# A change to a kernel

A Trainium2 kernel in raw Bass. Each change is traced through the code before it is run; then its result is given, and at the end why.

## The inputs

From the reference program:

~~~python
D_MODEL = 1024
BATCH = 1
SEQ = 512
DEPTH = 1
GLA_HEADS = 4
GLA_DK = 128
GLA_DV = 256
GLA_KW = GLA_HEADS * GLA_DK
GLA_VW = GLA_HEADS * GLA_DV
GATE_RANK = 16
GATE_NORMALIZER = 16.0
GLA_CHUNK = 64
CONV_WIDTH = 1024
CONV_GROUPS = 8
CONV_K = 3
PLE_DIM = 256
EPS = 1e-6
SPLITS = [GLA_KW, GLA_KW, GLA_VW, GLA_VW, GATE_RANK,
          CONV_WIDTH, CONV_WIDTH, CONV_WIDTH, CONV_WIDTH,
          D_MODEL, D_MODEL]
IN_COLS = sum(SPLITS)
MLSTM_HEADS = 4
MLSTM_DH = 128
MLSTM_W = MLSTM_HEADS * MLSTM_DH
MLSTM_CHUNK = 128
CONV_W = 5
N_MGATES = 4 * MLSTM_HEADS
DIFF_HEADS = 4
DIFF_DH = 64
DIFF_DV = 2 * DIFF_DH
DIFF_QK_W = DIFF_HEADS * 2 * DIFF_DH
DIFF_W = DIFF_HEADS * DIFF_DV
Q_BLOCK = 128
OFF_MQ = 0
OFF_MK = OFF_MQ + MLSTM_W
OFF_MV = OFF_MK + MLSTM_W
OFF_MO = OFF_MV + MLSTM_W
OFF_MG = OFF_MO + MLSTM_W
OFF_DQ = OFF_MG + N_MGATES
OFF_DK = OFF_DQ + DIFF_QK_W
OFF_DV = OFF_DK + DIFF_QK_W
OFF_GATE = OFF_DV + DIFF_W
N_BRANCH = 2
N_EXPERTS = 16
def setup_inputs(seed=0):
    out = dict(first_inputs(seed))
    for name, value in second_inputs(seed + 1).items():
        if name != "x":
            out[name + "_2"] = value
    return out
def setup_inputs(seed=0):
    import zlib
    import numpy as np
    out = dict(_drawn_inputs(seed))
    spreads = {}
    factors = {'b_merge': 8.0,
     'b_gk': 8.0,
     'gla_norm_g': 2.814,
     'norm_ple_g': 4.002,
     'norm_mix_g_2': 4.399,
     'conv_b_2': 63.433,
     'mlstm_norm_g_2': 24.998,
     'diff_norm_g_2': 8.0,
     'norm_ffn_g_2': 5.709,
     'norm_f_g_2': 31.003}
    for name, (base, spread) in spreads.items():
        noise = np.random.default_rng([zlib.crc32(name.encode()), seed]).standard_normal(out[name].shape)
        drawn = base * np.exp(spread * noise) if base else spread * noise
        out[name] = __import__('jax').numpy.asarray(drawn.astype(out[name].dtype))
    for name, factor in factors.items():
        out[name] = (out[name] * factor).astype(out[name].dtype)
    return out
~~~

## The kernel

This version passes the check below. Parts that the changes do not touch are left out, as marked.

~~~python
import math
from contextlib import ExitStack
import concourse.bass as bass
from concourse import mybir
F32 = mybir.dt.float32
F32R = mybir.dt.float32r
I32 = mybir.dt.int32
ALU = mybir.AluOpType
ACT = mybir.ActivationFunctionType
AX = mybir.AxisListType.X
P = 128
S = 512
TT = S // P
D = 1024
# ... lines 15 to 27 left out
NH, DDH, DDV = 4, 64, 128
LAM_INIT = 0.8 - 0.6 * math.exp(-0.3 * 0)
NE, CAP, FF = 16, 64, 2048
# ... lines 31 to 76 left out
        self.name, self.i, self.nk, self.bank, self.k0 = name, i, nk, bank, k0
# ... lines 78 to 92 left out
    def columns(name, i, w, off, bank=None):
# ... lines 94 to 100 left out
    def halves(name, w, banks=(None,)):
# ... lines 102 to 172 left out
    when, at = [], -1
# ... lines 174 to 180 left out
        at = max(at, -1 if n < SLOTS else want, free)
# ... lines 182 to 200 left out
class Steps:
    def __init__(self, sem, names, rounds=1):
        self.base = 0
        if isinstance(sem, Steps):
            self.base, sem = sem.base + sem.rounds * len(sem.names), sem.sem
        self.sem, self.names, self.rounds, self.next = sem, list(names), rounds, 0
        self.index = {n: k for k, n in enumerate(self.names)}
        assert len(self.index) == len(self.names)
    def done(self, instruction, name):
        assert self.next < len(self.names) * self.rounds, name
        want = self.names[self.next % len(self.names)]
        assert want == name, (name, want)
        self.next += 1
        instruction.then_inc(self.sem, 1)
    def count(self, name, i=0):
        return self.base + i * len(self.names) + (self.index[name] + 1)
def kernel_program(nc, xT_in, pT_in, table, tri_in, gla_mask_in, rstm_in, negm_in, m01_in, dist_in, tiles_in,
                   wgk_in, gkw_in, mgw_in, selg_in, diff_lam_2, w_router_2, experts_in, norm_f_g_2, x3_store, rows_store, out):
    ctx = ExitStack()
    with ctx:
        base = (nc.sbuf_base + 31) // 32 * 32
        def at(name, shape, kb, dt=F32):
            n = 4
            for d in shape[1:]:
                n *= d
            kb += 16 if kb >= 192 else 0
            assert base + kb * KB + n <= nc.sbuf_usable_end, (name, kb, n)
            return nc.alloc_sbuf_tensor_at(name, shape, dt, offset=base + int(kb * KB))
        def sem(name):
            return ctx.enter_context(nc.semaphore(name))
# ... lines 231 to 294 left out
        dgf = at("dgf", [P, TT, P], 200.5)
        rf = at("rf", [P, S], 202.5)
# ... lines 297 to 338 left out
        ring_a = at("ring_a", [P, RING_A + LATE, FF], 80)
        ring_b = at("ring_b", [P, RING_B, FF], 0)
        x2 = at("x2", [P, TT, D], 64)
# ... lines 342 to 348 stand in the diff
        selm = at("selm", [P, 32], 206.125)
        lg = at("lg", [P, TT, NE], 206.25)
        aff = at("aff", [P, TT, NE], 206.5)
        pos = at("pos", [P, TT, NE], 206.75)
        esm = at("esm", [P, 64], 207)
# ... lines 354 to 372 left out
        pickg = at("pickg", [P, TT, 2, CAP], 197.5)
        hid = at("hid", [P, 2, S], 201.5)
# ... lines 375 to 380 stand in the diff
        ident = at("ident", [P, P], 192)
        ones = at("ones", [P, P], 192.5)
        vec = at("vec", [P, NVEC], 193)
        eps = at("eps", [P, 1], 193.625)
        warm = at("warm", [P, 1], 193.6875)
        gf2 = at("gf2", [P, KD], 193.75)
        sm = at("sm", [P, 64], 194)
        dsm = at("dsm", [P, 64], 194.25)
# ... lines 389 to 394 stand in the diff
        def glog(i):
            return glog_b[:, i, :] if i < 2 else glog_a[:, (0, 4, 5, 1, 2, 3)[i - 2], :]
# ... lines 397 to 409 left out
        set_pool = Steps(sem("constants"), ["eps", "ones", "reset1", "reset"])
        set_act = Steps(sem("setup_act"), ["warm", "root"])
        set_dve = Steps(sem("setup_dve"), ["gf2", "gks", "mgs"])
        u_act = Steps(sem("mix_act"), [f"hi{k}" for k in range(KD)] + [f"sq{k}" for k in range(KD)] + ["root"])
        u_dve = Steps(sem("mix_dve"), [f"lo{k}" for k in range(KD)] + [f"sum{k}" for k in range(5, KD)] + ["sum", "R"])
        u_pool = Steps(sem("mix_pool"), [f"sum{k}" for k in range(1, 4)])
        u_pe = Steps(sem("mix_pe"), ["sum"])
# ... lines 417 to 421 left out
        gk_dve = Steps(sem("gate_dve"), [f"min{h}" for h in range(GH)]
                       + [f"{a}{h}" for h in range(GH) for a in ("sum", "scan")])
# ... lines 424 to 431 left out
        ss_act = Steps(sem("gla_squares"), [f"ss{h}" for h in range(GH)] + ["root"], 4)
        rs_dve = Steps(sem("gla_rstd"), ["rstd"], 4)
# ... lines 434 to 445 left out
        o1_pool = Steps(u_pool, [f"sum{k}" for k in range(1, KD)])
        p_act = Steps(sem("p_act"), ["hi0", "hi1"])
        p_dve = Steps(sem("p_dve"), ["lo0", "lo1"])
        r_one = Steps(sem("ple_sum"), ["sum", "R"])
        pr_act = Steps(sem("ple_root"), ["root"])
        pr_dve = Steps(sem("ple_rstd"), ["rstd", "dg", "R"])
# ... lines 452 to 454 left out
        f_one = Steps(sem("final_sum"), ["sum", "gates", "R"])
        fn_act = Steps(pr_act, ["root"])
        fn_dve = Steps(pr_dve, ["ma", "mb", "v", "rstd", "dg", "R", "gates"])
# ... lines 458 to 470 left out
        r_dve = Steps(gk_dve, ["f", "lf", "bf", "bb", "c", "mf", "mb", "g0", "g1", "l0", "l1", "am",
                                        "mo0", "mo1", "mi", "mi0", "mi1", "s0", "s1", "gm", "mt", "a1", "a2",
                                        "a3", "spd"])
        r_act = Steps(gk_act, ["bias", "abs", "exp", "ln", "sp", "nm", "e1", "e2", "e3", "cols0", "cols1", "spb"])
# ... lines 475 to 492 left out
        f_ag = Steps(o1_dve, [f"ag{m}" for m in range(MH * TT)] + ["rstd"])
        f_act = Steps(dc_act, ["root", "sig"])
# ... lines 495 to 505 left out
        d_a = Steps(l_cs, ["rec", "rl", "p", "a"], 16)
# ... lines 507 to 509 left out
        d_q = Steps(ss_act, ["q0", "q1", "q2", "q3", "root"], 4)
        d_r = Steps(l_arg, ["rstd"], 4)
# ... lines 512 to 520 left out
        s_rw = sem("router_in")
        s_tri = sem("triangle_in")
        s_g = sem("gain_in")
# ... lines 524 to 530 stand in the diff
        s_ring = [sem(f"ring_in{s}") for s in range(RING + EXTRA + 1)]
        s_used = sem("ring_used")
        x_pe = Steps(sem("gather_pe"), ["gather", "xgTa", "xgT"], 16)
        x_act = Steps(sem("gather_act"), ["xga", "xg"], 16)
        x_dve = Steps(sem("gather_dve"), [f"picks{t}" for t in range(TT)] + ["pick", "xea", "xe"], 16)
# ... lines 536 to 548 stand in the diff
            return dsm[:, c:c + width]
        def state_chunks(d):
            return list(range(TT)) if d == 0 else list(range(TT))[::-1]
        def mrow(h, d):
            return 32 * d + h
        def turn(name, i, first, count):
            k = SLOT.get((name, i), -1) - first
            return k if SLOT.get((name, i)) is not None and 0 <= k < count else None
# ... lines 557 to 592 left out
        def _(sp):
# ... lines 594 to 598 left out
            def load_weights(first, last):
                for m in range(first, last):
                    g, n = MOVES[m]
                    if g == ONCE:
                        sp.wait_ge(t_pe.sem, t_pe.count("thrT"))
# ... lines 604 to 646 left out
            for i, row in enumerate((2, 0, 1)):
                stage_done(sp, "out2", 2 * i + 3)
                load_weights(RING_A + row, RING_A + row + 1)
                load_weights(RING_A + row + 3, RING_A + row + 4)
            sp.wait_ge(t_pe.sem, t_pe.count("x3"))
# ... lines 652 to 658 stand in the diff
                sp.dma_start(out[0, t * P:(t + 1) * P, :], fin[:, t, :]).then_inc(s_store[t % 2], 16)
            for t in range(2):
                sp.wait_ge(s_store[t], 32)
        @block.gpsimd
        def _(pool):
            set_pool.done(pool.memset(eps[:, :], EPS), "eps")
# ... lines 665 to 668 left out
            for k in range(1, 4):
                pool.wait_ge(u_act.sem, u_act.count(f"sq{k}"))
                if k > 1:
                    pool.wait_ge(u_pool.sem, u_pool.count(f"sum{k - 1}"))
                a = xsq[:, 0, :] if k == 1 else xacc[:, :]
                u_pool.done(pool.tensor_tensor(xacc[:, :], a, xsq[:, k, :], ALU.add), f"sum{k}")
            for k in range(1, KD):
                pool.wait_ge(o1_act.sem, o1_act.count(f"sq{k}"))
                if k > 1:
                    pool.wait_ge(o1_pool.sem, o1_pool.count(f"sum{k - 1}"))
                a = psq[:, 0, :] if k == 1 else pacc[:, :]
                o1_pool.done(pool.tensor_tensor(pacc[:, :], a, psq[:, k % 2, :], ALU.add), f"sum{k}")
# ... lines 681 to 707 left out
            t_pool.done(pool.memset(rwg[:, :, :], 0.0), "zero")
# ... lines 709 to 715 left out
            t_pool.done(pool.iota(iot[:, :], pattern=[[1, CAP]], base=1, channel_multiplier=0,
                                  allow_small_or_imprecise_dtypes=True), "iota")
# ... lines 718 to 724 stand in the diff
                            f"y{t}")
        @block.scalar
        def _(act):
            act.dma_start(vec[:, :], table[:, P:P + NVEC]).then_inc(s_vec, 16)
            act.dma_start(ident[:, :], table[:, 0:P]).then_inc(s_table, 16)
            act.wait_ge(set_pool.sem, set_pool.count("eps"))
            set_act.done(act.activation(warm[:, :], eps[:, :], ACT.Copy), "warm")
# ... lines 732 to 739 left out
            def evict(gr):
# ... lines 741 to 755 left out
                elif name in ("ga", "gc"):
# ... lines 757 to 759 left out
                    read1(gr, scr[c][:, 0:S], ACT.Sigmoid, bias=vcol("merge", 8 * c + i))
# ... lines 761 to 763 left out
                elif name == "out":
                    read_done(act, "out", i)
                    o1_act.done(act.activation(g_hi[:, i, :], x1[:, i, :], ACT.Copy, scale=vcol("ple", i)), f"hi{i}")
                    if i >= 3:
                        act.wait_ge(o1_pool.sem, o1_pool.count(f"sum{i - 2}"))
# ... lines 769 to 852 left out
            def normed(i):
                act.wait_ge(rs_dve.sem, rs_dve.count("rstd", i))
# ... lines 855 to 875 left out
            def gate_rows():
                act.wait_ge(r_dve.sem, r_dve.count("s1"))
# ... lines 878 to 933 left out
            def biases(h):
# ... lines 935 to 939 left out
                d_al.done(act.activation(alih[:, :], alibi[:, :], ACT.Copy,
                                         scale=-(2.0 ** (-8 * (h + 1) / NH)) * DDH ** 0.5), "al")
            def attention(k):
# ... lines 943 to 954 left out
                if k >= 4 and (k - 4) % TT == TT - 1:
                    h = (k - 4) // TT
                    act.wait_ge(d_r.sem, d_r.count("rstd", h))
                    for c in range(TT):
                        d_od.done(act.activation(od[:, c, :], ps[:, 5 + h % 2, c * P:(c + 1) * P], ACT.Copy,
                                                 scale=dsm[:, 48 + c:49 + c]), f"o{c}")
# ... lines 961 to 973 left out
            def route_square(k):
                if k == 0:
                    act.wait_ge(do_lo.sem, do_lo.count("lo", NH - 1))
                elif k == 4:
                    act.wait_ge(t_pe.sem, t_pe.count("partA"))
                read_done(act, "out2", k)
                t_act.done(act.activation(rsq[:, k % 4, :], xT[:, k, :], ACT.Square), f"sq{k}")
            def chain(name, i):
# ... lines 982 to 999 left out
                elif (name, i) == ("proj", 4):
                    act.wait_ge(r_one.sem, r_one.count("sum"))
# ... lines 1002 to 1052 left out
            for k in range(KD):
                act.wait_ge(s_xk[k // 2], 16)
                u_act.done(act.activation(u_hi[:, k, :], x_in[:, k, :], ACT.Copy, scale=vcol("mix", k)), f"hi{k}")
# ... lines 1056 to 1062 left out
            act.wait_ge(u_pe.sem, u_pe.count("sum"))
            act.wait_ge(set_pool.sem, set_pool.count("eps"))
            u_act.done(act.activation(R[:, :], ps[:, 7, :], ACT.Sqrt, bias=eps[:, :], scale=1.0 / D), "root")
            for gr in STREAM:
# ... lines 1067 to 1079 left out
                    k = gr.i
                    act.wait_ge(s_p, 16)
                    p_act.done(act.activation(pT_hi[:, k, :], pT_raw[:, k, :], ACT.Copy), f"hi{k}")
# ... lines 1083 to 1090 stand in the diff
            for t, b in enumerate((0, 4, 6, 0)):
                act.wait_ge(t_pe.sem, t_pe.count(f"x{t}"))
                t_act.done(act.activation(x2[:, t, :].rearrange("p (d c) -> p d c", d=2), ps[:, b:b + 2, :], ACT.Copy), f"x{t}")
            act.wait_ge(s_tri, 16)
            t_act.done(act.activation(tri_r[:, :], tri_raw[:, :], ACT.Copy), "tri")
            t_act.done(act.activation(ones_r[:, :], ones[:, :], ACT.Copy), "ones")
# ... lines 1097 to 1101 left out
            for e in range(NE - 1):
                used(act, e, 7)
                for q in range(2):
                    e_act.done(act.activation(hid[:, q, :], ps[:, q, :], ACT.Silu), f"s{q}")
                gathered(e + 1)
                act.wait_ge(e_pe.sem, e_pe.count("hT", e))
                e_act.done(act.activation(hidT[:, 0, :, :], ps[:, 6, :], ACT.Copy), "hT0")
                act.wait_ge(e_pe.sem, e_pe.count("place", e))
                e_act.done(act.activation(place[:, :], ps[:, 5, :], ACT.Copy), "place")
                used(act, e, 23)
                e_act.done(act.activation(ye[:, :], ps[:, 4, :], ACT.Copy), "ye")
            used(act, NE - 1, 7)
            for q in range(2):
                last_act.done(act.activation(hid[:, q, :], ps[:, q, :], ACT.Silu), f"s{q}")
            act.dma_start(gbc[:, :], norm_f_g_2.partition_broadcast(P)).then_inc(s_g, 16)
# ... lines 1117 to 1129 stand in the diff
                        z_act.done(act.activation(zsq[:, t, :], acc[:, t, 0:S], ACT.Square, accum_out=esm[:, 16 + t:17 + t]),
                                   f"l{t}")
            act.wait_ge(z_dve.sem, z_dve.count("bias"))
            for t, b in enumerate((6, 7, 0, 1)):
                if t != 2:
                    act.wait_ge(last_pe.sem, last_pe.count(f"r{t}"))
                    half = ps[:, b, :]
                else:
                    act.wait_ge(z_dve.sem, z_dve.count(f"all{t}"))
                    half = acc[:, t, S:D]
                z_act.done(act.activation(zsq[:, TT + t, :], half, ACT.Square, accum_out=esm[:, 24 + t:25 + t]), f"r{t}")
# ... lines 1141 to 1147 stand in the diff
        def _(dve):
            def split1(n):
# ... lines 1150 to 1156 left out
            def low(out, value, high):
                return dve.tensor_tensor(out, value, high.bitcast(F32), ALU.subtract)
            def evict(gr):
# ... lines 1160 to 1189 left out
                elif name == "zc":
# ... lines 1191 to 1197 left out
                    cv_dve.done(low(yc_lo[:, i, :], y[:, 0:S], yc_hi[:, i, :]), "lo")
                    dve.wait_ge(cv_dve.sem, cv_dve.count("lo", i))
                elif name in ("ya", "yc"):
# ... lines 1201 to 1204 left out
                    if c:
# ... lines 1206 to 1209 left out
                        me_dve.done(low(e_lo[:, i, :], scr[3][:, 0:S], e_hi[:, i, :]), "lo")
# ... lines 1211 to 1220 left out
                elif name == "gate":
                    if i == 0:
                        dve.wait_ge(pr_act.sem, pr_act.count("root"))
# ... lines 1224 to 1280 left out
                elif name == "out2":
# ... lines 1282 to 1285 left out
                    if i == KD - 1:
                        dve.wait_ge(t_pe.sem, t_pe.count("partB"))
                        t_dve.done(dve.tensor_copy(lpart[:, :], ps[:, 2, :]), "part")
# ... lines 1289 to 1297 left out
            def log_gates():
# ... lines 1299 to 1302 left out
                for h in range(GH):
# ... lines 1304 to 1306 left out
                    dve.wait_ge(gk_dve.sem, gk_dve.count(f"sum{h}"))
# ... lines 1308 to 1340 left out
                a_dve.done(dve.copy_predicated(scoresT[:, :, :], gla_mask[:, :, :], tiles4(ps[:, 6, :])), "at")
# ... lines 1342 to 1351 left out
            def root(i):
                dve.wait_ge(ss_act.sem, ss_act.count("root", i))
# ... lines 1354 to 1369 left out
            def link(steps, ins, name):
                steps.done(ins, name)
                dve.wait_ge(steps.sem, steps.count(name))
# ... lines 1373 to 1377 left out
            def gate_forget():
                dve.wait_ge(r_act.sem, r_act.count("bias"))
# ... lines 1380 to 1406 left out
                link(r_dve, dve.tensor_tensor(sp_, g_, mi, ALU.add), "s0")
                link(r_dve, dve.tensor_tensor(sp_, sp_, mo, ALU.subtract), "s1")
# ... lines 1409 to 1422 left out
            def final_norm():
                dve.wait_ge(f_one.sem, f_one.count("sum"))
# ... lines 1425 to 1429 left out
                dve.wait_ge(fn_act.sem, fn_act.count("root"))
# ... lines 1431 to 1517 left out
            def mlstm_scale():
                dve.wait_ge(f_act.sem, f_act.count("root"))
# ... lines 1520 to 1545 left out
            def attention(k):
                if k >= 4 and (k - 4) % TT == TT - 1:
                    h = (k - 4) // TT
                    dve.wait_ge(d_q.sem, d_q.count("root", h))
                    d_r.done(dve.reciprocal(dsm[:, 48:52], dsm[:, 44:48]), "rstd")
                if k < ND:
# ... lines 1552 to 1557 left out
                    bias = alih[:, (TT - 1 - q) * P:(TT - 1 - q) * P + S]
# ... lines 1559 to 1563 left out
                if 0 <= k - 1 < ND:
# ... lines 1565 to 1567 left out
                    dve.wait_ge(d_a.sem, d_a.count("rec", n))
# ... lines 1569 to 1583 left out
            def chain(name, i):
# ... lines 1585 to 1633 left out
                elif (name, i) == ("ub", 3):
                    dve.wait_ge(t_pe.sem, t_pe.count("rf"))
                    link(t_dve, dve.tensor_copy(rf[:, :], ps[:, 2, :]), "rf")
# ... lines 1637 to 1653 left out
            def part(k):
# ... lines 1655 to 1673 left out
            for k in range(5, KD):
                dve.wait_ge(u_act.sem, u_act.count(f"sq{k}"))
                if k > 5:
                    dve.wait_ge(u_dve.sem, u_dve.count(f"sum{k - 1}"))
                u_dve.done(dve.tensor_tensor(xsq[:, 4, :], xsq[:, 4, :], xsq[:, k, :], ALU.add), f"sum{k}")
            for n in pre[3:]:
                if n == pre[4]:
                    dve.wait_ge(u_pool.sem, u_pool.count("sum3"))
                    dve.wait_ge(u_dve.sem, u_dve.count(f"sum{KD - 1}"))
                    u_dve.done(dve.tensor_tensor(xacc[:, :], xacc[:, :], xsq[:, 4, :], ALU.add), "sum")
                split1(n)
            dve.wait_ge(s_table, 16)
            dve.wait_ge(u_pe.sem, u_pe.count("sum"))
            dve.wait_ge(u_act.sem, u_act.count("root"))
            u_dve.done(dve.reciprocal(R[:, :], R[:, :]), "R")
            dve.wait_ge(u_dve.sem, u_dve.count("R"))
            for gr in STREAM:
# ... lines 1691 to 1703 left out
                if gr.name in ("q", "k"):
                    k = gr.g
                    part(k)
                    dve.wait_ge(h_act.sem, h_act.count(f"hi{k}"))
                    h_dve.done(low(n_lo[:, k, :], scr[2 + k % 2][:, 0:S], n_hi[:, k, :]), f"lo{k}")
# ... lines 1709 to 1711 left out
                if gr.name == "out" and gr.i < 2:
                    k = gr.i
                    dve.wait_ge(p_act.sem, p_act.count(f"hi{k}"))
                    p_dve.done(low(pT_lo[:, k, :], pT_raw[:, k, :], pT_hi[:, k, :]), f"lo{k}")
                if not early:
                    splits(gr)
                if (gr.name, gr.i) == ("gate", KD - 1):
                    gate_low(KD - 1)
# ... lines 1720 to 1727 stand in the diff
            link(t_dve, dve.reciprocal(esm[:, 8:12], esm[:, 4:8]), "rstd")
            link(t_dve, mul(lg[:, :, :], lg[:, :, :], per_token(8)), "lg")
            dve.wait_ge(t_act.sem, t_act.count("exp"))
            link(t_dve, dve.tensor_reduce(esm[:, 24:28], lg[:, :, :], AX, ALU.add), "sum")
            link(t_dve, dve.reciprocal(esm[:, 28:32], esm[:, 24:28]), "rec")
            dve.wait_ge(t_pool.sem, t_pool.count("inf"))
            t_dve.done(mul(affp[:, :, :, 0:NE].rearrange("p n h e -> p h n e"), lg[:, :, :].rearrange("p (h n) e -> p h n e", n=2),
                           esm[:, 28:32].rearrange("p (h n) -> p h n", n=2).unsqueeze(3).to_broadcast([P, 2, 2, NE])), "aff")
            t_dve.done(mul(aff[:, :, :], lg[:, :, :], per_token(28)), "affk")
            dve.wait_ge(t_pe.sem, t_pe.count("affT"))
            for n in range(CAP // 8):
                values = aw[:, :] if n else ps[0:64, 2, 0:S // 2]
                eight = top[:, 1 + 8 * n:9 + 8 * n]
                link(t_dve, dve.max(eight, values), f"top{n}")
                if n + 1 < CAP // 8:
                    link(t_dve, dve.match_replace(aw[:, :], eight, values, -1.0), f"rep{n}")
            link(t_dve, dve.tensor_copy(topb[:, :], top[32:64, :]), "topb")
            link(t_dve, dve.tensor_tensor(least[:, :], top[0:NE, :], topb[0:NE, ::-1], ALU.min), "least")
            link(t_dve, dve.tensor_reduce(thr[:, :], least[:, :], AX, ALU.max), "thr")
            dve.wait_ge(t_pe.sem, t_pe.count("thrT"))
            limit = ps[:, 3, 0:NE].unsqueeze(1).to_broadcast([P, TT, NE])
            t_dve.done(dve.tensor_tensor(chosen[:, 0, :, :], aff[:, :, :], limit, ALU.is_gt), "gt")
            t_dve.done(dve.tensor_tensor(chosen[:, 1, :, :], aff[:, :, :], limit, ALU.is_equal), "eq")
            dve.wait_ge(t_dve.sem, t_dve.count("gt"))
            t_dve.done(dve.tensor_reduce(gsum[:, :], chosen[:, 0, :, :].bitcast(F32).rearrange("p t e -> p e t"), AX, ALU.add), "gsum")
            dve.wait_ge(t_pe.sem, t_pe.count("count"))
            link(t_dve, mul(counted[:, :, :, :], chosen[:, :, :, :].bitcast(F32), ps[:, 2, 0:2 * TT * NE].rearrange(
                "p (a t e) -> p a t e", a=2, e=NE)), "counted")
            link(t_dve, dve.tensor_tensor(pos[:, :, :], counted[:, 0, :, :], counted[:, 1, :, :], ALU.add), "pos")
            dve.wait_ge(t_pool.sem, t_pool.count("iota"))
            gain = vec[:, col["ffn"]:col["ffn"] + KD].rearrange("p (h c) -> p c h", h=2).unsqueeze(3).to_broadcast([P, 4, 2, CAP])
            def choose(e):
                at = pos[:, :, e:e + 1].to_broadcast([P, TT, CAP])
                number = iot[:, :].unsqueeze(1).to_broadcast([P, TT, CAP])
                for t in range(TT):
                    x_dve.done(dve.tensor_scalar(picks[:, t, :], iot[:, :], pos[:, t, e:e + 1], esm[:, 8 + t:9 + t],
# ... lines 1764 to 1766 left out
            def entered(e):
                for n, name in enumerate(("xea", "xe")):
# ... lines 1769 to 1772 left out
            def placed(e):
                for t, b in enumerate((6, 4, 2, 6)):
# ... lines 1775 to 1779 left out
            for e in range(NE):
                if e:
                    placed(e - 1)
                    dve.wait_ge(e_pe.sem, e_pe.count("place", e - 1))
                else:
                    used(dve, 0, ONCE)
                weight = aff[:, :, e:e + 1].to_broadcast([P, TT, CAP])
# ... lines 1787 to 1790 left out
                    dve.wait_ge(e_dve.sem, e_dve.count("pg1", e))
                    choose(e + 1)
                if e + 1 < NE:
# ... lines 1794 to 1800 stand in the diff
                    e_dve.done(mul(hid[:, q, :], hid[:, q, :], ps[:, 2 + q, :]), f"hid{q}")
                if e + 1 < NE:
                    dve.wait_ge(e_pe.sem, e_pe.count("hT", e))
                else:
                    dve.wait_ge(last_pe.sem, last_pe.count("hT1"))
# ... lines 1806 to 1811 stand in the diff
            dve.wait_ge(s_g, 16)
# ... lines 1813 to 1818 stand in the diff
                if t == 1:
                    dve.wait_ge(last_pe.sem, last_pe.count("r2"))
                    z_dve.done(dve.tensor_tensor(acc[:, 2, S:D], acc[:, 2, S:D], ps[:, 0, :], ALU.add), "all2")
                dve.wait_ge(z_act.sem, z_act.count(f"root{t}"))
                link(z_dve, dve.reciprocal(esm[:, 32 + t:33 + t], esm[:, 20 + t:21 + t]), f"rstd{t}")
                half = acc[:, t, S:D] if t == 2 else ps[:, b, :]
                z_dve.done(dve.scalar_tensor_tensor(out=fin[:, t, S:D], in0=half, scalar=esm[:, 32 + t:33 + t],
                                                    in1=gbc[:, S:D], op0=ALU.mult, op1=ALU.mult), f"y{t}")
        @block.tensor
        def _(pe):
            def group1(gr):
# ... lines 1830 to 1835 left out
                if (name, i) == ("k", 3):
                    pe.wait_ge(u_act.sem, u_act.count("root"))
# ... lines 1838 to 1853 left out
                if len(gr.tiles) == 4:
                    hi, lo = (n_hi, n_lo) if name == "v" else (h_hi, h_lo)
                    t = i % 4
                    for k in range(KD):
# ... lines 1858 to 1863 left out
                        for m, (lt, rt) in enumerate(((hi, d_hi), (hi, d_lo), (lo, d_hi))):
# ... lines 1865 to 1869 left out
                if name in ("gk", "mg"):
# ... lines 1871 to 1876 left out
                    for k in range(KD):
# ... lines 1878 to 1880 left out
                        mm = pe.matmul(ps[c:c + 32, gr.bank, :], w[:, k, :], x[:, k, :], start=k < 4, stop=k >= 4,
                                       skip_group_check=True)
# ... lines 1883 to 1954 left out
                    pe.wait_ge(a_dve.sem, a_dve.count("at", i - 1))
# ... lines 1956 to 1965 left out
                pe.wait_ge(a_dve.sem, a_dve.count("at", i))
# ... lines 1967 to 1989 left out
                    pe.wait_ge(a_dve.sem, a_dve.count("at", i + 1))
# ... lines 1991 to 2105 left out
            def chain(name, i):
                if (name, i) == ("q", 2):
                    pe.wait_ge(u_dve.sem, u_dve.count("sum"))
# ... lines 2109 to 2121 left out
                elif (name, i) == ("proj", 4):
                    pe.wait_ge(o1_pool.sem, o1_pool.count(f"sum{KD - 1}"))
# ... lines 2124 to 2144 left out
                elif (name, i) == ("ub", 1):
                    pe.wait_ge(t_dve.sem, t_dve.count("dgf"))
# ... lines 2147 to 2159 left out
            def logits_part(rows, name):
# ... lines 2161 to 2164 left out
                for k in rows:
                    pe.wait_ge(t_act.sem, t_act.count(f"sq{k}"))
# ... lines 2167 to 2170 left out
            for gr in STREAM:
                group1(gr)
                chain(gr.name, gr.i)
                if (gr.name, gr.i) == ("out2", 5):
# ... lines 2175 to 2177 left out
                    pe.wait_ge(t_dve.sem, t_dve.count("rwg"))
# ... lines 2179 to 2184 left out
            def by_token(w, part, first):
                for t in range(TT):
                    tok = slice(t * P, (t + 1) * P)
                    mm = pe.matmul(ps[:, 3, t * 32:(t + 1) * 32], part[:, tok], w, start=first and t == 0, stop=True,
                                   skip_group_check=True)
                return mm
            pe.wait_ge(t_dve.sem, t_dve.count("part"))
# ... lines 2192 to 2194 left out
            pe.wait_ge(t_act.sem, t_act.count(f"sq{KD - 1}"))
# ... lines 2196 to 2198 left out
            pe.wait_ge(t_dve.sem, t_dve.count("aff"))
# ... lines 2200 to 2203 left out
            pe.wait_ge(t_act.sem, t_act.count("x0"))
            tokens_first(3, 0)
            pe.wait_ge(t_dve.sem, t_dve.count("thr"))
            t_pe.done(pe.transpose(ps[:, 3, 0:NE], thr[:, 0:1].to_broadcast([NE, P]), ident[0:NE, 0:NE]), "thrT")
            pe.wait_ge(t_act.sem, t_act.count("ones"))
            pe.wait_ge(t_dve.sem, t_dve.count("eq"))
            both = ps[:, 2, 0:2 * TT * NE].rearrange("p (a t e) -> p a t e", a=2, e=NE)
            pe.matmul(both, tri_r[:, :], chosen[:, :, :, :], start=True, stop=False, skip_group_check=True)
            for t in range(TT - 1):
                pe.matmul(both[:, :, t + 1:, :], ones_r[:, :], chosen[:, :, t, :].unsqueeze(2).to_broadcast([P, 2, TT - 1 - t, NE]),
                          start=False, stop=False, skip_group_check=True)
            pe.wait_ge(t_dve.sem, t_dve.count("gsum"))
            t_pe.done(pe.matmul(both[:, 1, :, :], ones[:, :], gsum[:, :].unsqueeze(1).to_broadcast([P, TT, NE]),
                                start=False, stop=True, skip_group_check=True), "count")
            pe.wait_ge(t_act.sem, t_act.count(f"x{TT - 1}"))
            def gather(e):
                if e >= 2:
                    pe.wait_ge(e_dve.sem, e_dve.count("o1", e - 2))
                for t in range(TT):
                    pe.wait_ge(x_dve.sem, x_dve.count(f"picks{t}", e))
                    for d in range(2):
                        mm = pe.matmul(ps[d * CAP:(d + 1) * CAP, 5, :], picks[:, t, :], x2[:, t, d * S:(d + 1) * S],
                                       start=t == 0, stop=t == TT - 1, skip_group_check=True)
# ... lines 2227 to 2242 left out
            def put(e, t, d, bank, start):
                half = slice(d * CAP, (d + 1) * CAP)
                return pe.matmul(ps[:, bank, :], place[half, t * P:(t + 1) * P], ye[half, :], start=start, stop=True,
                                 skip_group_check=True)
            def placed(e):
                pe.wait_ge(e_act.sem, e_act.count("ye", e))
                for t, banks in enumerate(((6, 7), (4, 5), (2, 3), (6, 7))):
                    if t == 3:
                        pe.wait_ge(e_dve.sem, e_dve.count("o0", e))
                    for d in range(2):
                        mm = put(e, t, d, banks[d], True)
                    e_pe.done(mm, f"o{t}")
            def gate_up(e, n):
                m, k = n // KD, n % KD
                chunk(e, n)
                for q in range(2):
                    for half in range(2):
                        mm = pe.matmul(ps[half * CAP:(half + 1) * CAP, 2 * m + q, :], xe[:, k, :],
                                       slot(e, n)[:, (2 * q + half) * S:(2 * q + half + 1) * S],
                                       start=k == 0, stop=k == KD - 1, skip_group_check=True)
                mm.then_inc(s_used, 1)
            def down(e, i):
                n = 16 + i
                chunk(e, n)
                for j in range(2):
                    q, half, c = i // 4, i // 2 % 2, 2 * i % 4 + j
                    for d in range(2):
                        mm = pe.matmul(ps[d * CAP:(d + 1) * CAP, 4, :], hidT[:, q, c, half * CAP:(half + 1) * CAP],
                                       slot(e, n)[:, j * D + d * S:j * D + (d + 1) * S],
                                       start=i == 0 and j == 0, stop=i == 7 and j == 1, skip_group_check=True)
                mm.then_inc(s_used, 1)
            def last_down(i):
                chunk(NE - 1, 16 + i)
                for j in range(4):
                    n, half = i % 4 * 4 + j, j % 2
                    mm = pe.matmul(ps[half * CAP:(half + 1) * CAP, 4 + i // 4, :],
# ... lines 2279 to 2286 stand in the diff
                for j in range(2):
                    k = i % 4 * 2 + j
                    for half in range(2):
                        mm = pe.matmul(ps[half * CAP:(half + 1) * CAP, 2 + i // 4, :], xe[:, k, :],
                                       slot(NE - 1, KD + i)[:, (2 * j + half) * S:(2 * j + half + 1) * S],
                                       start=k == 0, stop=k == KD - 1, skip_group_check=True)
# ... lines 2293 to 2299 left out
            def residual(t, d, bank):
                pe.matmul(ps[:, bank, :], ident[:, :], acc[:, t, d * S:(d + 1) * S], start=True, stop=False, skip_group_check=True)
            gather(0)
            gather_turned(0)
            for e in range(NE - 1):
# ... lines 2305 to 2323 left out
                pe.wait_ge(e_act.sem, e_act.count("hT0", e))
                pe.wait_ge(e_dve.sem, e_dve.count("hT1", e))
                for i in range(8):
                    if i == 6:
                        pe.wait_ge(x_dve.sem, x_dve.count("xe", e + 1))
                        e_pe.done(place_turned(e), "place")
# ... lines 2330 to 2334 left out
            for n in range(1, 2 * KD):
# ... lines 2336 to 2341 left out
                if n == 8:
                    pe.wait_ge(e_dve.sem, e_dve.count("o1", e - 1))
                    last_pe.done(place_turned(e), "place")
# ... lines 2345 to 2348 left out
                elif n == 13:
                    last_pe.done(hidden_turned(e, 2, (0,)), "hT0")
            pe.wait_ge(last_act.sem, last_act.count("hT0"))
            for i in range(8):
                if i == 2:
                    pe.wait_ge(e_dve.sem, e_dve.count("hT1", e))
                last_down(i)
                if i == 0:
# ... lines 2357 to 2372 stand in the diff
    from concourse.bass_utils import run_bass_kernel_spmd
    def columns(w, off, n=P):
        k = w.shape[0] // P
        part = np.zeros((P, KD, P), np.float32)
        part[:, 0:k, 0:n] = w[:, off:off + n].reshape(k, P, n).transpose(1, 0, 2)
        return part.reshape(P, KD * P)
# ... lines 2379 to 2388 left out
    def narrow(w, offsets, n):
        part = np.zeros((P, KD, 32), np.float32)
        for m, off in enumerate(offsets):
            part[:, :, m * n:(m + 1) * n] = w[:, off:off + n].reshape(KD, P, n).transpose(1, 0, 2)
        return part
    def vectors():
# ... lines 2395 to 2399 left out
        for name, n in VEC:
            at = P + COL[name]
            if name == "mgb":
                for m, r in enumerate((0, 32, 64, 96)):
# ... lines 2404 to 2408 left out
    def slot_rows(g):
        e, n = divmod(g, PER)
        if e == NE - 1 and KD <= n < 16:
            q, i = divmod(n - KD, 4)
            part = inputs["w_up_e_2"][0, e, i * 2 * P:(i + 1) * 2 * P, q * D:(q + 1) * D]
            return part.reshape(2, P, D).transpose(1, 0, 2).reshape(P, FF)
        if n < 16:
            return inputs[("w_gate_e_2", "w_up_e_2")[n // 8]][0, e, n % 8 * P:(n % 8 + 1) * P]
        if e == NE - 1:
            d, i = divmod(n - 16, 4)
            part = inputs["w_down_e_2"][0, e, i * S:(i + 1) * S, d * S:(d + 1) * S]
            return part.reshape(4, P, S).transpose(1, 0, 2).reshape(P, FF)
        return inputs["w_down_e_2"][0, e, (n - 16) * 2 * P:(n - 15) * 2 * P].reshape(2, P, D).transpose(1, 0, 2).reshape(P, FF)
# ... lines 2422 to 2472 left out
~~~

## The check

Each version is built for the chip and then run in the instruction-level simulator with its race detector on. The run must end, and the outputs must be finite and agree with the reference within bounds. A version can fail by a data race, a semaphore race, a deadlock, NaN or inf, wrong values, a read of memory that it has not written, or a refusal by the build. The simulator fills memory that was never written with NaN and refuses most reads of bytes that still belong to an earlier tile.

## Change 1, to the kernel above

~~~diff
--- before.py
+++ after.py
@@ -342,7 +342,6 @@
         acc = at("acc", [P, TT, D], 48)
         rsq = at("rsq", [P, 4, S], 194.5)
         lpart = at("lpart", [P, S], 202.5)
-        lraw = at("lraw", [P, TT, 32], 198.5)
         rwg = at("rwg", [P, KD, 32], 204.5)
         rw = at("rw", [P, KD, NE], 205.5)
         one16 = at("one16", [P, 32], 206)
@@ -375,6 +374,10 @@
         hidT = at("hidT", [P, 2, 4, P], 201.5)
         ye = at("ye", [P, S], 199.5)
         place = at("place", [P, S], 197.5)
+        place_hi = at("place_hi", [P, S], 64, F32R)
+        place_lo = at("place_lo", [P, S], 66, F32R)
+        ye_hi = at("ye_hi", [P, 2, S], 68, F32R)
+        ye_lo = at("ye_lo", [P, 2, S], 72, F32R)
         zsq = at("zsq", [P, 2 * TT, S], 32)
         gbc = at("gbc", [P, D], 160)
         fin = at("fin", [P, TT, D], 16)
@@ -389,6 +392,7 @@
         m01 = at("m01", [P, 2, P], 206.6875)
         scr = [at(f"scr{n}", [P, S + 4], 194.5 + 2.03125 * n) for n in range(5)]
         ps = ctx.enter_context(nc.psum_tensor("ps", [P, 8, S], F32))
+        logits = ps[:, 3, 0:TT * 32].rearrange("p (t c) -> p t c", c=32)
         col = COL
         def vcol(name, k=0):
             return vec[:, col[name] + k:col[name] + k + 1]
@@ -524,7 +528,7 @@
         t_pe = Steps(sem("route_pe"), ["rf", "partA", "partB", "logits", "x0", "x1", "affT", "x2", "x3", "thrT", "count"])
         t_act = Steps(sem("route_act"), [f"sq{k}" for k in range(KD)] + ["root", "exp"] + [f"x{t}" for t in range(TT)]
                       + ["tri", "ones"])
-        t_dve = Steps(sem("route_dve"), ["dgf", "rf", "rwg", "part", "raw", "mx", "sub", "rstd", "lg", "sum", "rec", "aff", "affk"]
+        t_dve = Steps(sem("route_dve"), ["dgf", "rf", "rwg", "part", "mx", "sub", "rstd", "lg", "sum", "rec", "aff", "affk"]
                       + [f"{a}{n}" for n in range(CAP // 8) for a in ("top", "rep")][:-1]
                       + ["topb", "least", "thr", "gt", "eq", "gsum", "counted", "pos"])
         t_pool = Steps(sem("route_pool"), ["zero", "zero1", "one", "sel1", "sel2", "sel3", "iota", "pad", "inf"])
@@ -536,13 +540,14 @@
         e_pe = Steps(sem("expert_pe"), ["hT", "place", "o0", "o1", "o2", "o3"], 15)
         e_act = Steps(sem("expert_act"), ["s0", "s1", "hT0", "place", "ye"], 15)
         last_pe = Steps(e_pe, ["place", "hT0", "hT1"] + [f"{a}{t}" for a in "lr" for t in range(TT)])
-        last_act = Steps(e_act, ["s0", "s1", "place", "hT0", "ye0", "ye1"])
+        last_act = Steps(e_act, ["s0", "s1", "place", "place_hi", "hT0", "ye0", "ye1"])
         e_dve = Steps(sem("expert_dve"), ["pg0", "pg1", "hid0", "hid1", "hT1", "o0", "o1", "o2", "o3"], 16)
+        last_dve = Steps(sem("last_dve"), ["place_lo", "ye_lo0", "ye_lo1"])
         z_act = Steps(sem("final_act"), ["warm"] + [f"l{t}" for t in range(TT)]
-                      + [f"{a}{t}" for t in range(TT) for a in ("r", "root")] + ["y2", "y3"])
+                      + [f"{a}{t}" for t in range(TT) for a in ("r", "root")] + ["y3"])
         z_dve = Steps(sem("final_dve"), [f"{a}{t}" for a in ("sum", "g") for t in range(TT)] + ["bias"]
                       + ["rstd0", "y0", "all2", "rstd1", "y1", "rstd2", "y2", "rstd3", "y3"])
-        z_pool = Steps(sem("final_pool"), ["y0", "y1"])
+        z_pool = Steps(sem("final_pool"), ["y0", "y1", "y2"])
         s_store = [sem(f"stored{t}") for t in range(2)]
         def small(n, at, width):
             c = 12 + n % 2 * 12 + at
@@ -652,7 +657,7 @@
             load_weights(RING - LATE, len(MOVES))
             for t in range(TT):
                 sp.wait_ge(z_dve.sem, z_dve.count(f"y{t}"))
-                if t < 2:
+                if t < 3:
                     sp.wait_ge(z_pool.sem, z_pool.count(f"y{t}"))
                 else:
                     sp.wait_ge(z_act.sem, z_act.count(f"y{t}"))
@@ -718,7 +723,7 @@
             pool.wait_ge(t_pe.sem, t_pe.count("logits"))
             t_pool.done(pool.memset(affp[:, :, :, NE:32], 0.0), "pad")
             t_pool.done(pool.memset(top[:, 0:1], BIG), "inf")
-            for t in range(2):
+            for t in range(3):
                 pool.wait_ge(z_dve.sem, z_dve.count(f"rstd{t}"))
                 pool.wait_ge(z_dve.sem, z_dve.count(f"g{t}"))
                 z_pool.done(pool.tensor_tensor(fin[:, t, 0:S], fin[:, t, 0:S], esm[:, 32 + t:33 + t].to_broadcast([P, S]), ALU.mult),
@@ -1083,8 +1088,8 @@
                 chain(gr.name, gr.i)
             act.wait_ge(set_act.sem, set_act.count("warm"))
             set_act.done(act.activation(warm[:, :], eps[:, :], ACT.Sqrt), "root")
-            act.wait_ge(t_dve.sem, t_dve.count("raw"))
-            t_act.done(act.activation(esm[:, 4:8], lraw[:, :, NE], ACT.Sqrt, bias=eps[:, :], scale=1 / D), "root")
+            act.wait_ge(t_pe.sem, t_pe.count("logits"))
+            t_act.done(act.activation(esm[:, 4:8], logits[:, :, NE], ACT.Sqrt, bias=eps[:, :], scale=1 / D), "root")
             act.dma_start(tri_raw[:, :], tri_in[:, :]).then_inc(s_tri, 16)
             act.wait_ge(t_dve.sem, t_dve.count("lg"))
             t_act.done(act.activation(lg[:, :, :], lg[:, :, :], ACT.Exp), "exp")
@@ -1117,13 +1122,14 @@
             z_act.done(act.activation(esm[:, 40:41], eps[:, :], ACT.Sqrt), "warm")
             act.wait_ge(last_pe.sem, last_pe.count("place"))
             last_act.done(act.activation(place[:, :], ps[:, 5, :], ACT.Copy), "place")
+            last_act.done(act.activation(place_hi[:, :], ps[:, 5, :], ACT.Copy), "place_hi")
             act.wait_ge(last_pe.sem, last_pe.count("hT0"))
             last_act.done(act.activation(hidT[:, 0, :, :], ps[:, 2, :], ACT.Copy), "hT0")
             for d in range(2):
                 used(act, NE - 1, 19 + 4 * d)
                 if d:
                     act.wait_ge(last_pe.sem, last_pe.count(f"l{TT - 1}"))
-                last_act.done(act.activation(ye[:, :], ps[:, 4 + d, :], ACT.Copy), f"ye{d}")
+                last_act.done(act.activation(ye_hi[:, d, :], ps[:, 4 + d, :], ACT.Copy), f"ye{d}")
                 if d == 0:
                     for t in range(TT):
                         act.wait_ge(z_dve.sem, z_dve.count(f"sum{t}"))
@@ -1141,7 +1147,7 @@
                 act.wait_ge(z_act.sem, z_act.count(f"r{t}"))
                 z_act.done(act.activation(esm[:, 20 + t:21 + t], esm[:, 24 + t:25 + t], ACT.Sqrt, bias=esm[:, 28 + t:29 + t],
                                           scale=1 / D), f"root{t}")
-            for t in (2, 3):
+            for t in (3,):
                 act.wait_ge(z_dve.sem, z_dve.count(f"rstd{t}"))
                 z_act.done(act.activation(fin[:, t, 0:S], fin[:, t, 0:S], ACT.Copy, scale=esm[:, 32 + t:33 + t]), f"y{t}")
         @block.vector
@@ -1720,8 +1726,7 @@
             def per_token(c):
                 return esm[:, c:c + 4].unsqueeze(2).to_broadcast([P, TT, NE])
             dve.wait_ge(t_pe.sem, t_pe.count("logits"))
-            link(t_dve, dve.tensor_copy(lraw[:, :, :], ps[:, 3, 0:TT * 32].rearrange("p (t c) -> p t c", c=32)), "raw")
-            raw = lraw[:, :, 0:NE]
+            raw = logits[:, :, 0:NE]
             link(t_dve, dve.tensor_reduce(esm[:, 12:16], raw, AX, ALU.max), "mx")
             link(t_dve, dve.tensor_tensor(lg[:, :, :], raw, per_token(12), ALU.subtract), "sub")
             dve.wait_ge(t_act.sem, t_act.count("root"))
@@ -1794,7 +1799,8 @@
                     used(dve, e, 15)
                     dve.wait_ge(e_act.sem, e_act.count("s1", e))
                 else:
-                    dve.wait_ge(last_act.sem, last_act.count("s1"))
+                    dve.wait_ge(last_act.sem, last_act.count("place_hi"))
+                    last_dve.done(low(place_lo[:, :], place[:, :], place_hi[:, :]), "place_lo")
                 for q in range(2):
                     if e + 1 == NE:
                         used(dve, e, 11 + 4 * q)
@@ -1806,6 +1812,8 @@
                 e_dve.done(dve.tensor_copy(hidT[:, 1, :, :], tiles4(ps[:, 7 if e + 1 < NE else 3, :])), "hT1")
                 if e + 1 < NE:
                     entered(e + 1)
+            dve.wait_ge(last_act.sem, last_act.count("ye0"))
+            last_dve.done(low(ye_lo[:, 0, :], ps[:, 4, :], ye_hi[:, 0, :]), "ye_lo0")
             for t, b in enumerate((2, 3, 2, 3)):
                 dve.wait_ge(last_pe.sem, last_pe.count(f"l{t}"))
                 z_dve.done(dve.tensor_tensor(acc[:, t, 0:S], acc[:, t, 0:S], ps[:, b, :], ALU.add), f"sum{t}")
@@ -1813,6 +1821,8 @@
             for t in range(TT):
                 dve.wait_ge(z_dve.sem, z_dve.count(f"sum{t}"))
                 z_dve.done(mul(fin[:, t, 0:S], acc[:, t, 0:S], gbc[:, 0:S]), f"g{t}")
+            dve.wait_ge(last_act.sem, last_act.count("ye1"))
+            last_dve.done(low(ye_lo[:, 1, :], ps[:, 5, :], ye_hi[:, 1, :]), "ye_lo1")
             dve.wait_ge(z_act.sem, z_act.count(f"l{TT - 1}"))
             z_dve.done(dve.tensor_scalar(esm[:, 28:32], esm[:, 16:20], 1 / D, EPS, ALU.mult, ALU.add), "bias")
             for t, b in enumerate((6, 7, 0, 1)):
@@ -2279,8 +2289,13 @@
                                    hidT[:, n // 8, n % 4, n // 4 % 2 * CAP:(n // 4 % 2 + 1) * CAP],
                                    slot(NE - 1, 16 + i)[:, j * S:(j + 1) * S], start=n < 2, stop=n >= 14, skip_group_check=True)
                 mm.then_inc(s_used, 1)
-            def last_put(t, bank, start):
-                return pe.matmul(ps[:, bank, :], place[:, t * P:(t + 1) * P], ye[:, :], start=start, stop=True,
+            def high_puts(d, tokens, banks, kept):
+                for t, bank in zip(tokens, banks):
+                    for part in (place_hi, place_lo):
+                        pe.matmul(ps[:, bank, :], part[:, t * P:(t + 1) * P], ye_hi[:, d, :], start=bank not in kept and part is place_hi,
+                                  stop=False, skip_group_check=True)
+            def low_put(d, t, bank):
+                return pe.matmul(ps[:, bank, :], place_hi[:, t * P:(t + 1) * P], ye_lo[:, d, :], start=False, stop=True,
                                  skip_group_check=True)
             def last_up(i):
                 chunk(NE - 1, KD + i)
@@ -2357,16 +2372,25 @@
                     last_pe.done(hidden_turned(e, 2, (1,)), "hT1")
                 elif i == 4:
                     pe.wait_ge(last_act.sem, last_act.count("ye0"))
-                    last_pe.done(last_put(0, 2, True), "l0")
-                    last_pe.done(last_put(1, 3, True), "l1")
+                    pe.wait_ge(last_dve.sem, last_dve.count("place_lo"))
+                    high_puts(0, (0, 1), (2, 3), ())
+                    pe.wait_ge(last_dve.sem, last_dve.count("ye_lo0"))
+                    for t in range(2):
+                        last_pe.done(low_put(0, t, 2 + t), f"l{t}")
                 elif i == 5:
                     for t in (2, 3):
                         pe.wait_ge(z_dve.sem, z_dve.count(f"sum{t - 2}"))
-                        last_pe.done(last_put(t, t, True), f"l{t}")
+                        high_puts(0, (t,), (t,), ())
+                        last_pe.done(low_put(0, t, t), f"l{t}")
             residual(3, 1, 1)
             pe.wait_ge(last_act.sem, last_act.count("ye1"))
-            for t, b in enumerate((6, 7, 0, 1)):
-                last_pe.done(last_put(t, b, t == 2), f"r{t}")
+            banks = (6, 7, 0, 1)
+            for t in (0, 2):
+                high_puts(1, (t, t + 1), banks[t:t + 2], (6, 7, 1))
+                if t == 0:
+                    pe.wait_ge(last_dve.sem, last_dve.count("ye_lo1"))
+                for u in (t, t + 1):
+                    last_pe.done(low_put(1, u, banks[u]), f"r{u}")
 def kernel(**inputs):
     import numpy as np
     import concourse.bacc as bacc
~~~

### Trace

1. The diff, hunk by hunk.
 - `lraw` is removed (SBUF 198.5). New `place_hi` is at 64, `place_lo` at 66, `ye_hi` at 68..72 and `ye_lo` at 72..76, all F32R.
 - `logits` is a view of PSUM bank 3, columns 0:128.
 - `t_dve` loses "raw", `last_act` gains "place_hi", and `last_dve` is new with its own semaphore.
 - `z_act` loses "y2" and `z_pool` gains it. SP, Pool and ACT loops follow.
 - The ACT root reads `logits` after "logits". DVE reads `raw` from PSUM for "mx" and "sub".
 - The last expert splits place and ye into high and low parts, and `last_put` becomes three matmuls per output.

2. SBUF at 64..76 KiB. `x2 = at("x2", [P, TT, D], 64)` is 4*1024*4 = 16 KiB, so it covers 64..80. `ring_a` starts at 80, `acc` covers 48..64, `zsq` 32..48, `fin` 16..32. The new tiles lie wholly in `x2`. Is x2 still being read? Its readers on PE are the `gather(e)` matmuls. The last is gather(15), issued during expert 14. ACT writes `place_hi` after waiting `last_pe.count("place")`, where place needs expert 15's gathered tokens and PE completes matmuls in program order. The read of x2 by the output init (`acc`) belongs to left-out lines. The last x2 reads precede "place" on PE, so this closes.

3. ACT's sequence in the last expert is s0, s1, place, place_hi, hT0, ye0, ye1. `Steps.done` asserts the order s0, s1, place, place_hi, hT0, ye0, ye1, which matches. `last_act` has a base of 15*5 = 75, so place_hi is count 79, and the list is the tail user of that semaphore. Both `place` and `place_hi` read bank 5 from one engine, so no collision arises. Is bank 5 read by another engine then? PE wrote it at "place" before the wait.

4. DVE low for place: `low(place_lo, place, place_hi)` casts `high.bitcast(F32)`. It waits count("place_hi") = 79, which covers place (78), on the same ACT queue with increments in order. Inputs are two SBUF tensors from partition 0. The wait used to be for s1 (77); now DVE waits for "place_hi" before hid0/hid1. Could that deadlock? ACT's place_hi needs PE "place", issued at n == 8. At n == 8 PE waits `e_dve.count("o1", e - 1)`, which is expert 14's o1, done by `placed(e - 1)` at the head of e = 15 on DVE, before this wait. `place_turned(15)` reads `pickg`, whose writes "pg0" and "pg1" for 15 precede this point on DVE. PE then proceeds: "hT0" at n == 13 needs hid0, which DVE produces after this wait; no PE step before n == 8 needs hid. ACT's `place` needs only PE "place". ACT's s0 and s1 come after `used(15, 7)`, reached at PE's n = 7. ACT's `gbc` dma and the `warm` activation follow. The order is PE n8 → ACT place_hi → DVE hid → PE n13. No cycle.

5. Does `place_turned` at n == 8 write bank 5 while something reads it? The old code had the same order; the added ACT read is a second read of bank 5. The next writer of bank 5 is `last_down` i >= 4, bank `4 + i // 4` = 5. PE reaches it after `pe.wait_ge(last_act.sem, last_act.count("hT0"))`, count 80, above place_hi's 79. That closes it.

6. PSUM bank 4 for `ye_lo0`: ACT reads ps[4] for ye0, then DVE waits ye0 and reads ps[4]. Both cannot overlap. Bank 5 is being written by PE i = 4..7 meanwhile, a separate bank. For `ye_lo1`, DVE waits ye1 and reads ps[5]. The next writers to 4 or 5 are none: r banks are 6, 7, 0, 1. DVE `low` takes one PSUM input and one SBUF input, within the rule of the Trainium skill's PSUM page that a VectorE instruction may take at most one tensor input from PSUM.

7. Does DVE order cause a deadlock? DVE: hT1 → wait ye0 → ye_lo0 → wait l0. PE at i == 4 waits ye0 and place_lo, issues high_puts on banks 2 and 3, waits ye_lo0, then low_put. ye0 needs `used(15, 19)`, which is i = 3's increment. Good. Later DVE does sum0..3, g0..3, then waits ye1. ye1 on ACT waits l3, then first does the d == 0 loop of squares, which waits sum t. PE l2 waits sum0, l3 waits sum1. Then DVE `ye_lo1`, then "bias" after l3 of z_act. ACT's l squares come before ye1 on ACT: d == 0 handles them before d = 1. They need sum0..3 on DVE, available. ye1 needs `used 23`, i = 7. PE then waits ye1, issues high_puts for 6 and 7, waits ye_lo1, and lows. DVE reaches ye_lo1 without needing r. No cycle.

8. Banks 2 and 3 reuse at i == 4. Bank 2 was read by ACT hT0 (`ps[:, 2, :]`), waited. Bank 3 was read by DVE hT1 from bank 3, and PE waits `e_dve.count("hT1", e)` at i == 2. Earlier readers, hid on banks 2 and 3, precede. At i == 5, t = 2 writes bank 2 after sum0, t = 3 bank 3 after sum1. Good.

9. Start flags. high_puts(0, ..., kept=()): place_hi start=True, place_lo start=False, low start=False stop=True. Two banks are opened separately. For d = 1, kept (6, 7, 1) hold residuals: bank 1 from `residual(3, 1, 1)` printed just above, 6 and 7 from unprinted lines with the old flag `t == 2` equally only bank 0 starting. Bank 0 starts True. Consistent. Partial product is hi*hi + lo*hi + hi*lo, the usual split.

10. Operand dtypes: place_hi is F32R with ye_hi F32R, both written as F32R by ACT or DVE. `low` output F32R is as with `e_lo`. The sum of K over 128 partitions: place [P, 512] rows d*CAP halves. `ye_hi` [P, S] per d: last_down writes halves half*CAP by j parity, so the stacked halves sum partial products while place is duplicated; shape is unchanged from `last_put`. Mixing an F32 `ident` residual with F32R in one bank is fine: PSUM is fp32 and has_written bits persist.

11. SBUF hazards on low tiles: PE reads ye_hi[:, 0] and ACT writes ye_hi[:, 1]: distinct bytes. The old ye needed the l3 wait; it remains.

12. Logits without copy. ACT root reads bank 3 (`logits[:, :, NE]`) on "logits", and DVE "mx" reads bank 3 on the same count, then "sub" reads it again. ACT and DVE both wait `t_pe.count("logits")` and nothing orders ACT's Sqrt read against DVE's `tensor_reduce`. Is there another wait? DVE waits `t_act.count("root")` only after "sub"; ACT's earlier instruction is the warm Sqrt, waiting only set_act. Previously ACT waited "raw" and read SBUF. The PSUM page of the Trainium skill says any two engines on one bank and quadrant collide, read with read included, even on disjoint columns.

13. Does a later writer of bank 3 wait? tokens_first(3, 0) and thrT write bank 3. PE waits t_dve "aff" first, after DVE's "sub" and root wait, so writes are ordered.

14. Pool y2: `fin[:, 2, 0:S]` is SBUF; waits rstd2 and g2; SP waits z_pool y2. Pool's y2 is ordered after g2; DVE writes only the S:D half. z_act order: root3, then y3. Fine.

15. Weighing. Schedules, splits, flags and steps close. One place remains open: bank 3 is read by ScalarE and VectorE at once, both released by the one "logits" increment, with ACT's small 4-column Sqrt and DVE's 64-element reduce starting together. All quadrants are shared. The forecast is a PSUM bank conflict reported by the race detector.

Verdict before the run: it fails with a data race (chance of passing: 18 in 100).

### Result

The version failed with a data race.

~~~text
PsumBankConflict: PSUM bank conflict (core 0): Activation READ(ps) and the earlier DVE READ(ps) both use PSUM bank 3, partitions 0-31, and nothing orders them: the earlier instruction is DVE instruction #908 and engine Activation is only synchronized with DVE instructions through #907.
Prior Instruction I-4287 : DVE TensorReduce wait:S[route_pe]>=4 out=[dt.float32@esm_170_set+12:[[64, 128], [1, 4]]] in=[dt.float32@ps_set+1536:[[4096, 128], [32, 4], [1, 16]]] op=AluOpType.max axis=AxisListType.X  update:S[route_dve]++1
Current Instruction I-2178 : ACT Activation wait:S[route_pe]>=4 out=[dt.float32@esm_170_set+4:[[64, 128], [1, 4]]] in=[dt.float32@ps_set+1552:[[4096, 128], [32, 4]], dt.float32@eps_205_set:[[1, 128], [1, 1]], 0.0009765625, 0] func=ActivationFunctionType.Sqrt  update:S[route_act]++1
~~~

## Trying a fix

Step 12 found this fault: Activation I-2178 ("root") and DVE #908, I-4287 ("mx"), both wait `route_pe` >= 4 and read bank 3. Activation is synchronized only through DVE #907. Waiting for "sub" orders "root" after both VectorE reads, where the removed "raw" wait stood.

~~~diff
--- before.py
+++ after.py
@@ -1089,5 +1089,5 @@
             act.wait_ge(set_act.sem, set_act.count("warm"))
             set_act.done(act.activation(warm[:, :], eps[:, :], ACT.Sqrt), "root")
-            act.wait_ge(t_pe.sem, t_pe.count("logits"))
+            act.wait_ge(t_dve.sem, t_dve.count("sub"))
             t_act.done(act.activation(esm[:, 4:8], logits[:, :, NE], ACT.Sqrt, bias=eps[:, :], scale=1 / D), "root")
             act.dma_start(tri_raw[:, :], tri_in[:, :]).then_inc(s_tri, 16)
~~~

"mx" and "sub" need only "logits", and VectorE waits for "root" after "sub", so the new wait makes no cycle. "sub" also carries the order after TensorE, and later writes of bank 3 follow "aff". No count or space changes. The main risk is a second fault that the early stop hid, above all left-out users of the 64 to 76 KiB bytes under the new split tiles; the printed lines there close, so passing is likely. Chance of passing: 82 in 100.

The patched version passed the check.

The run confirms that waiting for "sub" ends the conflict with no deadlock or second fault in the simulator; it was not run on a chip. The order is needed, so the patch cures the fault. It gives up the overlap of the Sqrt with "mx" and "sub", but keeps the copy removed. The forecast's worry about left-out users of 64 to 76 KiB was a guess, and none showed. No run tested the other hunks alone.

## Why change 1 failed

Two engines may not be in one PSUM bank and quadrant unordered, reads and disjoint columns included: so say the message and the Trainium skill's PSUM page. Before the change DVE alone read bank 3 here, and ACT read SBUF after "raw". That page measured such read pairs on trn2: an error status and mostly wrong data. On a chip the values read could be wrong if the reads overlap, which a common release makes likely; this version was not run on one.

The trace in hindsight. The forecast was right. Step 12 decided it, and step 15 counts the reads correctly: 4 Sqrt elements and 4 × 16 = 64 reduced.

Step 13 is likely false where it says "tokens_first(3, 0) and thrT write bank 3". ACT copies x3 with b = 0 from `ps[:, b:b + 2, :]`, so token 3 uses banks 0 and 1; `tokens_first` itself is left out. Of the two, only thrT is printed as a write of bank 3.

Step 7 says "ye1 on ACT waits l3, then first does the d == 0 loop of squares". The squares are in d == 0 and come before the l3 wait, as the step later says itself.

Step 2 is likely false where it says that place "needs expert 15's gathered tokens". By step 4, `place_turned(15)` reads `pickg`; its body is left out. The order of the gathers' `x2` reads before "place" rests on TensorE's program order instead.

Steps 2, 4, 8, 9 and 10 lean on left-out lines. The patched version keeps the new splits and puts, so their doubts are settled for the simulator.

To carry over. When a change removes an SBUF copy and lets consumers on ScalarE and VectorE read the PSUM bank directly, check that waits, direct or through a chain, order each ScalarE read against each VectorE read in the same bank and quadrant; a shared wait on the producer does not.
